# A change to a kernel

A Trainium2 kernel in raw Bass. Each change is traced through the code before it is run; then its result is given, and at the end why.

## The inputs

From the reference program:

~~~python
D_MODEL = 2048
BATCH = 1
SEQ = 256
DEPTH = 1
CTX_LEN = 256
GRID_W = 64
MIX_W = 2 * D_MODEL
SSD_W = MIX_W // 2
SSD_HEADS = 32
SSD_HEAD_DIM = SSD_W // SSD_HEADS
SSD_GROUPS = 8
SSD_STATE = 128
SSD_CHUNK = 128
CONV_W = 5
MLP_W = MIX_W - SSD_W
MLP_GROUPS = 16
MLP_GROUP_DIM = MLP_W // MLP_GROUPS
MLP_CHUNK = 128
GN = SSD_GROUPS * SSD_STATE
XBC_W = SSD_W + 2 * GN
DT_W = 2 * SSD_HEADS
IN_W = XBC_W + DT_W + SSD_W + 3 * MLP_W
EPS = 1e-6
DEPTH_2 = 2
N_EVEN = (DEPTH_2 + 1) // 2
N_ODD = DEPTH_2 // 2
A_HEAD_DIM = 64
A_HEADS = D_MODEL // 128
A_KV_HEADS = A_HEADS // 8
A_WIDTH = A_HEADS * A_HEAD_DIM
A_KV_WIDTH = A_KV_HEADS * A_HEAD_DIM
WINDOW = 128
A_BLOCK = 128
ROPE_THETA = 10000.0
B_HEAD_DIM = 128
B_HEADS = (D_MODEL // 2) // B_HEAD_DIM
B_WIDTH = B_HEADS * B_HEAD_DIM
B_CHUNK = 16
LB_FLOOR = 1e-30
C_HEAD_DIM = 128
C_HEADS = D_MODEL // C_HEAD_DIM
C_WIDTH = C_HEADS * C_HEAD_DIM
C_BLOCK = 128
EVEN_IN = sum(EVEN_SPLITS)
EVEN_MIX = A_WIDTH + B_WIDTH
def setup_inputs(seed=0):
    out = dict(first_inputs(seed))
    for name, value in second_inputs(seed + 1).items():
        if name != "x":
            out[name + "_2"] = value
    return out
def setup_inputs(seed=0):
    import zlib
    import numpy as np
    out = dict(_drawn_inputs(seed))
    spreads = {}
    factors = {'ctx': 4.622,
     'c_ctx': 4.426,
     'b_ada': 4.169,
     'g_post': 3.173,
     'conv_b': 8.0,
     'd_skip': 5.058,
     'g_ssd': 4.526,
     'g_v': 8.0,
     'b_s': 5.33,
     'g_mlp': 4.696,
     'ln_even_2': 4.652,
     'q_norm_a_2': 8.0,
     'k_norm_a_2': 8.0,
     'sinks_a_2': 7.825,
     'g_norm_b_2': 7.903,
     'ln_odd_2': 5.619}
    for name, (base, spread) in spreads.items():
        noise = np.random.default_rng([zlib.crc32(name.encode()), seed]).standard_normal(out[name].shape)
        drawn = base * np.exp(spread * noise) if base else spread * noise
        out[name] = __import__('jax').numpy.asarray(drawn.astype(out[name].dtype))
    for name, factor in factors.items():
        out[name] = (out[name] * factor).astype(out[name].dtype)
    return out
~~~

## The kernel

This version passes the check below. Parts that the changes do not touch are left out, as marked.

~~~python
import numpy as np
import concourse.bass as bass
from concourse import mybir
from contextlib import ExitStack
F32 = mybir.dt.float32
F32R = mybir.dt.float32r
ALU = mybir.AluOpType
ACT = mybir.ActivationFunctionType
AX = mybir.AxisListType
P = 128
D = 2048
KT = D // P
SEQ = 256
NT = SEQ // P
EPS = 1e-6
NCOL = 512
UPC = 8
# ... lines 18 to 44 left out
for _t, _rows in enumerate(VEC_TILES):
    _r = 0
# ... lines 47 to 57 left out
def constants():
# ... lines 59 to 75 left out
    return base, np.stack(lev, 1).astype(f).reshape(P, 8 * P)
PHASES = [
    ("B0", 1, "wide", 512), ("BD", 1, "pair", 320), ("B1", 1, "half", 256), ("X", 4, "wide", 512), ("C", 2, "feat", 512),
    ("V", 4, "tok", 512), ("U", 4, "tok", 512), ("M", 4, "tok", 512), ("S", 4, "tok", 512),
    ("O1", 8, "tok2", 512),
    ("BF0", 1, "feat", 512), ("BQ0", 1, "feat", 512), ("BF1", 1, "feat", 512), ("BQ1", 1, "feat", 512),
    ("AK", 1, "tok", 256), ("AQ", 2, "tok", 512), ("BI", 2, "tok", 512), ("BG", 2, "tok", 512), ("AG", 2, "tok", 512),
    ("O2", 4, "tok", 512),
# ... lines 84 to 100 stand in the diff
    return len([m for m in range(n + 1) if ada_slot(m) == ada_slot(n)])
X1_ORDER = [(0, 0), (0, 1), (1, 0), (1, 1), (0, 2), (1, 2), (0, 3), (1, 3)]
X1_DONE = [1 + max(n for n, (_, p) in enumerate(X1_ORDER) if p == q) for q in range(4)]
GATE_BEAT = [-13, -11, -9, -7, -3] + [19 + (19 * n) // 13 for n in range(27)]
O1_ORDER = [(0, 1), (1, 1), (0, 0), (1, 0), (2, 1), (3, 1), (2, 0), (3, 0)]
O1_LAST = {r: n for n, (r, g) in enumerate(O1_ORDER) if not g}
# ... lines 107 to 110 left out
def banks_of(ph, mode, j):
    if mode == "wide":
# ... lines 113 to 140 left out
def two_blocks_kernel(nc, ins, out):
    chunk0, c = {}, 0
    before, told = {}, {}
    uses, tells = [0] * 4, [0] * 4
    for name, n, mode, _ in PHASES:
# ... lines 146 to 164 left out
    def at(name, kb, shape, dt=F32):
        t = nc.alloc_sbuf_tensor_at(name, shape, dt, offset=base + int(kb * 1024))
        return t
    RAW = at("raw", 0, [P, 4, 2, NCOL])
    RAW7 = at("raw_first", 128, [P, RING, 4, 2, 256])
    RAW3 = at("raw_early", 48, [P, EARLY, 4, 2, 256])
    ada_raw = lambda n: RAW3[:, n] if n < EARLY else RAW7[:, ada_slot(n) - EARLY]
    WHI = at("w_hi", 16, [P, 4, 2, NCOL], F32R)
# ... lines 173 to 177 left out
    VT = at("vec_t", kb, [P, 4, P]); kb += 2
    BCS = at("bc_small", kb, [P, 160]); kb += 0.625
    kb += 0.5
    MOD = at("mod", kb, [P, 6, KT]); kb += 0.375
    ADAV = at("ada_v", kb, [P, 48, 2]); kb += 0.375
    STAT = at("stat", kb, [P, 64]); kb += 0.25
    DTV = at("dt", kb, [P, 4, 64]); kb += 1
    ACS = at("acs", kb, [P, 3, NT, 64]); kb += 1.5
    WCX = at("w_ctx", kb, [P, NT, 64]); kb += 0.5
    ART = at("acs_rows", kb, [64, SEQ]); kb += 1
    assert kb * 1024 + base <= nc.sbuf_usable_end, kb
# ... lines 189 to 195 stand in the diff
    ADP = at("ada_parts", 124, [P, 4, 2])
    IDD = at("ident_pair", 126.5, [P, 64])
    SC = at("c_wide", 190, [P, KT, 32])
# ... lines 199 to 214 left out
    T = at("t", 96, [P, NT, D])
# ... lines 216 to 235 left out
    GNC = at("g_norm_b_col", kb2 + 0.5625, [P, 1])
# ... lines 237 to 282 left out
    ACC = [nc.alloc_psum_tensor(f"acc{b}", [P, 512], F32) for b in range(4)]
    SB = [nc.alloc_psum_tensor(f"side{b}", [P, 512], F32) for b in range(4)]
    ctx = ExitStack()
    with ctx:
# ... lines 287 to 289 left out
        sc_ok, xss_ok, xsum_done = sem("sc_ok"), sem("xss_ok"), sem("xsum_done")
        w0_half, xrow_ok, xr_ok = sem("w0_half"), sem("xrow_ok"), sem("xr_ok")
        gate_in, gate_used, gac_in = [sem(f"gate_in{x}") for x in range(3)], sem("gate_used"), [sem(f"gac_in{x}") for x in range(2)]
        raw_in = [sem(f"raw_in{s}") for s in range(4)]
        ada_in, ada_used, hh_ok = [sem(f"ada_in{s}") for s in range(EARLY + RING)], sem("ada_used"), sem("hh_ok")
        hi_ready, lo_ready, unit_used = sem("hi_ready"), sem("lo_ready"), sem("unit_used")
        acc_done = [sem(f"acc_done{b}") for b in range(3)]
        acc_free = [sem(f"acc_free{b}") for b in range(4)]
        vec_ok, ada_done, ada_ok, mod_ok = sem("vec_ok"), sem("ada_done"), sem("ada_ok"), sem("mod_ok")
        pair_ok, zero_ok = sem("ident_pair_ok"), sem("zero_ok")
        h_ok = sem("h_ok")
# ... lines 301 to 316 left out
        nsq_ok, nrt_ok, rstd_ok = sem("norm_squares_ok"), sem("norm_root_ok"), sem("rstd_ok")
# ... lines 318 to 334 left out
        def full(eng, ph, j, b, i=0, step=1):
            if b == banks_of(ph, mode_of[ph], j)[-1]:
                last = 2 * UPC - 1 if ph == "B0" else (chunk0[ph] + j + 1) * UPC
                eng.wait_ge(unit_used, last if isinstance(i, int) and i == 0 else i * (step * UPC) + last)
            else:
                eng.wait_ge(acc_done[b], told[ph, j][b] + 1 + i)
        def ada_bank(e):
            return SB[0] if e == 1 else SB[3]
# ... lines 343 to 365 left out
        def split_steps(eng, one, ph, c, j, mid, evict, last=False, before_evict=3, start=3):
# ... lines 367 to 372 left out
            for u in range(before_evict):
                if not last:
                    one(c + 1, u, nn)
                if UPC + u in mid:
                    mid[UPC + u]()
            evict()
        @block.sync
        def _(sp):
            sp.dma_start(CON[:, 0:P], dram["const_a"][:, 0:P]).then_inc(con_in, 16)
            for i in range(4):
# ... lines 383 to 389 stand in the diff
                else:
                    if u >= 4:
                        sp.wait_ge(lo_ready, u - 3)
                    name, n = ("w_odd", 320) if u % 2 else ("w_even", NCOL)
                    sp.dma_start(RAW[:, u % 4, :, 0:n], dram[name][u // 2]).then_inc(raw_in[u % 4], 16)
            def load(ph, c, j, src, col, n, kt0=0, side=None):
                if not isinstance(c, int):
                    col = sp.snap(col)
                for u in range(UPC):
                    sp.wait_ge(lo_ready, c * UPC + u - 3)
                    k = (kt0 + 2 * u) % (w_of[src].shape[1])
                    sp.dma_start(RAW[:, u % 4, :, 0:n],
                                 w_of[src][:, k:k + 2, bass.ds(col, n)]).then_inc(raw_in[u % 4], 16)
# ... lines 403 to 426 left out
            def gate_load(b):
                for n in range(32):
                    if GATE_BEAT[n] == b:
# ... lines 430 to 433 left out
                        sp.dma_start(GS[:, n % 3].rearrange("p k n -> p (k n)"), dram["gate_units"][n]).then_inc(gate_in[n % 3], 16)
# ... lines 435 to 472 left out
        def _(pe):
            def passes(l, r):
                return ((l[0], r[0]), (l[0], r[1]), (l[1], r[0]))
            def unit(ph, c, u, pair, first, last, kt0=0, mode=None, turn=0, m=None, free={}, ts=range(NT), kks=range(2), mid={}):
# ... lines 477 to 480 left out
                done = []
                if mode in ("wide", "half", "pair"):
                    bank = SB[1:3] if mode == "pair" else ACC
                    for b in range(4 if mode == "wide" else 2):
                        if b in free:
                            pe.wait_ge(acc_free[b], free[b])
                        for kk in kks:
                            kt = 2 * u + kk
# ... lines 489 to 496 left out
                    if mode == "pair":
                        if m == 1:
                            pe.wait_ge(mod_ok, 2)
                        for kk in range(2):
                            kt = 2 * u + kk
# ... lines 502 to 506 left out
                        done = [(0, o)]
                elif mode == "feat":
                    for b4 in range(4):
                        b = 2 * pair + b4 // 2
                        for kk in range(2):
                            kt = 2 * u + kk
# ... lines 513 to 520 left out
                else:
                    for t in ts:
                        b = 2 * pair + t
                        for kk in range(2):
                            kt = (2 * u + kk + turn) % KT
# ... lines 526 to 537 left out
            def chunk(ph, c, j, i=0, hooks={}, kt0=0, first=True, last=True, pair=None, mode=None, turn=0, ahead={}, split=False):
                mode = mode_of[ph] if mode is None else mode
                pair = pair_of(ph, j) if pair is None else pair
                for u in range(4 if split else UPC):
# ... lines 542 to 553 left out
                    done = unit(ph, c, u, pair, first and u == 0, lastu, kt0, mode, turn, free=free)
                    done[-1][1].then_inc(unit_used, 1)
                    if u in hooks:
                        hooks[u]()
                if split:
                    for t in range(NT):
                        for u in range(4, UPC):
                            done = unit(ph, c, u, pair, False, u == UPC - 1, kt0, mode, turn, ts=(t,))
                            if t:
                                done[-1][1].then_inc(unit_used, 1)
                            if t == 0 and u in hooks:
# ... lines 565 to 609 stand in the diff
                if n >= 4:
                    pe.wait_ge(t_free, n - 3)
                elif cb == 0:
                    pe.wait_ge(dtc_ok, 1)
                elif cb < 3:
# ... lines 615 to 634 left out
            def cums():
# ... lines 636 to 643 left out
                for t, d, m0, m1 in ((0, 0, "gt", "one"), (1, 0, None, "gt"), (0, 1, "lt", None), (1, 1, "one", "lt")):
                    terms = [(m, s) for s, m in ((0, m0), (1, m1)) if m]
                    for x, (m, s) in enumerate(terms):
                        nc.tensor.matmul(SB[2][:, 128 + t * 64 + d * 32:128 + t * 64 + d * 32 + 32], con(m),
                                         a(2 + s, d * 32, d * 32 + 32), start=x == 0, stop=x == len(terms) - 1)
                for d, t, m0, m1 in ((0, 0, "le", None), (0, 1, "one", "le"), (1, 0, "ge", "one"), (1, 1, None, "ge")):
                    terms = [(m, s) for s, m in ((0, m0), (1, m1)) if m]
                    for x, (m, s) in enumerate(terms):
                        o = nc.tensor.matmul(SB[3][0:64, d * 256 + t * P:d * 256 + (t + 1) * P],
                                             A2[:, s], con(m),
                                             start=x == 0, stop=x == len(terms) - 1)
                o.then_inc(cums_done, 1)
# ... lines 656 to 662 stand in the diff
                o.then_inc(dt_turned, 1)
            hk = {1: turn_dt, 5: lambda: turn_ctx_b(0, 0), 7: lambda: turn_ctx_b(0, 1)}
            chunk("B1", chunk0["B1"], 0, hooks=hk)
            X0, C0 = chunk0["X"], chunk0["C"]
# ... lines 667 to 671 left out
            chunk("X", X0, 0, hooks=hk)
            chunk("X", X0 + 1, 1, hooks={
# ... lines 674 to 712 left out
            def ssd_y(g, r):
# ... lines 714 to 716 left out
                for t in range(NT):
                    for k in range(NT):
                        for c in (0, 64):
                            o = nc.tensor.matmul(SB[2][c:c + 64, t * 256 + r * HD:t * 256 + (r + 1) * HD],
                                                 MM[:, r % 2, k, t * P + c:t * P + c + 64],
                                                 XH[:, k, bass.ds(g * 256 + r * HD, HD)], start=k == 0, stop=k == NT - 1,
                                                 tile_position=(0, c))
# ... lines 724 to 746 left out
            def turn_half(src, ok, n_ok, x, k0, prior):
# ... lines 748 to 753 left out
                for k in range(2):
                    for t in range(NT):
                        kt = 2 * x + k
# ... lines 757 to 790 left out
            def att_level(hb, l):
# ... lines 792 to 801 left out
                for h in range(4):
# ... lines 803 to 806 left out
                    for k in range(NT):
# ... lines 808 to 812 left out
                        else:
                            o0 = (2 * h + k) * 64
                            for c in (0, 64):
                                o = nc.tensor.matmul(later(SB[2 * (n % 2)][c:c + 64, o0:o0 + 64], l),
                                                     KI[:, hb, h, k * P + c:k * P + c + 64],
                                                     right(QD[:, hb, h, sl], l), start=True, stop=True,
                                                     tile_position=(0, c))
# ... lines 820 to 837 left out
            def scores(i):
                banks = [side_bank(SIDE_USER["scores", 2 * i + y]) for y in range(2)]
                for y in range(2):
                    r = slice(64 * y, 64 * y + 64)
                    nc.tensor.matmul(banks[y][:, 0:P], QT[r, i, 0:P], KTT[r, i // 4, P:], start=True, stop=True,
                                     tile_position=(64 * y, 0))
                for y in range(2):
                    r = slice(64 * y, 64 * y + 64)
                    nc.tensor.matmul(banks[y][:, P:384], QT[r, i, P:], KTT[r, i // 4, :], start=True, stop=True,
                                     tile_position=(64 * y, 0)).then_inc(sc_done, 1)
# ... lines 848 to 925 left out
            def stick_scores(h):
# ... lines 927 to 932 left out
                nc.tensor.matmul(b[:, 256:384], k[:, P:], q[:, P:], start=False, stop=True,
                                 skip_group_check=True).then_inc(z_done, 1)
            def stick_sums(h):
# ... lines 936 to 939 left out
                for s in parts:
                    o = nc.tensor.matmul(b[:, 128:256], NEG3[:, 1, :], s[:, 256:384], start=False, stop=True,
                                         skip_group_check=True)
# ... lines 943 to 983 left out
            chunk("O3", C3 + 16, 0, kt0=KT, hooks=beats3(16),
                  ahead={u: (lambda u=u: pe.wait_ge(y2_lo, 16 + u + 1)) for u in range(UPC)})
# ... lines 986 to 988 left out
        def _(act):
            seq = Seq(act, act_seq)
            def hi(c, u, n):
                act.wait_ge(raw_in[u % 4], (c * 2 + (u // 4 + 1)) * 16)
                if not (isinstance(c, int) and c * UPC + u < 4):
                    act.wait_ge(unit_used, c * UPC + (u - 3))
                act.copy(WHI[:, u % 4, :, 0:n], RAW[:, u % 4, :, 0:n]).then_inc(hi_ready, 1)
            act.dma_start(VT[:, 0, 0:32], dram["vecs"][:, 0:32]).then_inc(con_in, 16)
            act.wait_ge(con_in, 32)
            act.activation(VT[:, 0, 0:32], VT[:, 0, 0:32], ACT.Silu).then_inc(vec_ok, 1)
            act.wait_ge(vec_ok, 1)
# ... lines 1000 to 1015 stand in the diff
                o.then_inc(hh_ok, 1)
            def z_out(z, bank):
                act.copy(grid(z)[:, :, 2:2 + GRID_W], rows(bank))
                act.copy(z[:, ZX + 2:ZX + 2 + SEQ], bank[:, SEQ:]).then_inc(z_ok, 1)
            def evict_pair():
                act.wait_ge(unit_used, 2 * UPC)
                for b in range(2):
                    z_out(ZB2[:, b, :], SB[1 + b])
                act.copy(DTC[:], SB[0][:]).then_inc(dtc_ok, 1)
            def evict_wide(n, c, i=0, ph="B0", j=0):
# ... lines 1026 to 1034 left out
            def evict_feat(n, ph, j):
                for b4 in range(4):
# ... lines 1037 to 1041 left out
                    act.copy(grid(ZB[:, b4])[:, :, 2:2 + GRID_W], rows(ACC[b][:, (b4 % 2) * SEQ:(b4 % 2 + 1) * SEQ])).then_inc(z_ok, 1)
# ... lines 1043 to 1060 left out
            def dt_exp():
                act.wait_ge(dtr_ok, 2)
                act.activation(AW[:, 1], AW[:, 1], ACT.Exp, scale=-1.0).then_inc(dte_ok, 1)
                act.activation(AW[:, 2, 0], BCS[:, 64:128], ACT.Exp)
                act.wait_ge(dte_ok, 1)
                act.activation(AW[:, 1], AW[:, 1], ACT.Ln, bias=1.0).then_inc(dtl_ok, 1)
            def cum_out():
                act.wait_ge(cums_done, 1)
                s = SB[2][:, 0:128].rearrange("p (t h) -> p t h", t=NT)
                act.copy(ACS[:, 0], s).then_inc(cums_ok, 1)
                act.activation(ACS[:, 1], s, ACT.Copy, scale=-1.0).then_inc(cums_ok, 1)
# ... lines 1072 to 1078 left out
            def states_out(k):
                act.wait_ge(st_done, k * 2 + 1)
                for d in range(2):
                    act.wait_ge(st_done, k * 2 + d + 1)
                    act.copy(ST[:, d, bass.ds(k * 512, 512)], SB[d][:]).then_inc(st_free, 1)
            H = lambda f, *a: (lambda: f(*a))
            def first_hi(m):
                act.wait_ge(raw_in[m % 4], (m // 4 + 1) * 16)
                if m >= 4:
                    act.wait_ge(unit_used, m - 3)
                n = 320 if m % 2 else NCOL
                act.copy(WHI[:, m % 4, :, 0:n], RAW[:, m % 4, :, 0:n]).then_inc(hi_ready, 1)
            c1 = chunk0["B1"]
# ... lines 1092 to 1105 stand in the diff
            act.wait_ge(zero_ok, 1)
            evict_wide(0, 0)
            for u in range(3):
# ... lines 1109 to 1112 left out
            X0, C0 = chunk0["X"], chunk0["C"]
            mid = {4 + cb: H(silu_b, 1, cb) for cb in range(4)}
            mid[3] = lambda: (silu_b(0, 2), dt_exp(), silu_b(0, 3))
            split_steps(act, hi, "X", X0, 0, mid, H(evict_wide, 8, X0, 0, "X", 0))
            split_steps(act, hi, "X", X0 + 1, 1, {3: cum_out, **{4 + cb: H(silu_x, 8 + cb, cb) for cb in range(4)}},
# ... lines 1118 to 1121 left out
                split_steps(act, hi, "X", i + (X0 + 2), 0, mid, H(evict_wide, i * 4 + 16, 0, i, "X", 2))
            def x_last(cb):
# ... lines 1124 to 1126 left out
                act.copy(XC[:, :, cb * P:(cb + 1) * P], s[:, 2:4]).then_inc(t_free, 1)
# ... lines 1128 to 1135 left out
            def v_out(j):
                for t in range(NT):
# ... lines 1138 to 1140 left out
                    act.activation(ACC[b][:], ACC[b][:], ACT.Square,
                                   accum_out=STAT[:, 16 + 4 * t + j:17 + 4 * t + j]).then_inc(v_ok, 1)
                    act.wait_ge(v_ok, 2 * j + t + 1)
                    act.sem_inc(acc_free[b], 1)
            def v_std():
                act.wait_ge(vstd_ok, 1)
                act.activation(STAT[:, 26:28], STAT[:, 24:26], ACT.Sqrt).then_inc(vstd_ok, 1)
# ... lines 1148 to 1172 left out
            def exps(g, r):
# ... lines 1174 to 1176 left out
                for d, k, o0, n in ((0, 0, 0, 256), (0, 1, 256, P), (1, 0, 640, P), (1, 1, 384, 256)):
                    o = act.activation(e[:, o0:o0 + n], e[:, o0:o0 + n], ACT.Exp,
                                       bias=ACS[:, 1, k, bass.ds(g * 4 + (32 * d + r), 1)])
# ... lines 1180 to 1209 left out
            split_steps(act, hi, "S", cS, 0, ssd_mid(6), H(gate_out, "S", 0, 0, 8))
            split_steps(act, hi, "S", cS + 1, 1, ssd_mid(7), H(gate_out, "S", 1, 0, 10))
# ... lines 1212 to 1224 left out
            def half_hi(dst, gname, x, k0):
                act.wait_ge(h_turned, 8 * k0 + x + 1)
                for k in range(2):
                    kt = 2 * x + k
                    act.activation(dst[:, kt, :], SB[x % 4][:, k * SEQ:(k + 1) * SEQ], ACT.Copy,
                                   scale=vec(gname, kt)).then_inc(h_hi, 1)
# ... lines 1231 to 1237 left out
            split_steps(act, hi, "S", cS + 2, 2, {3: H(squares, T, t_ok, 8, 32, tsq_ok),
                                                  5: lambda: (root(tstd_ok, 40), y_squares(0))},
                        H(gate_out, "S", 2, 0, 12))
# ... lines 1241 to 1244 left out
            split_steps(act, hi, "S", cS + 3, 3, mid, H(gate_out, "S", 3, 0, 14))
# ... lines 1246 to 1257 left out
            def o_out(r, ts=range(NT)):
                for t in ts:
# ... lines 1260 to 1263 left out
                    act.activation(DUMP[:], ACC[b][:], ACT.Square,
                                   accum_out=STAT[:, 16 + 4 * t + r:17 + 4 * t + r]).then_inc(osq_ok, 1)
# ... lines 1266 to 1274 left out
            def o_root(t):
                act.wait_ge(ostd_ok, 2 * t + 1)
                act.activation(STAT[:, 58 + t:59 + t], STAT[:, 56 + t:57 + t], ACT.Sqrt).then_inc(ostd_ok, 1)
# ... lines 1278 to 1284 left out
            def in_squares(L, q):
                for t in range(NT):
                    act.wait_ge(x_ok, 8 + 2 * q + t + 1 if L else X1_DONE[q])
                    n = 8 * L + 2 * q + t
                    act.wait_ge(nsq_ok, n + 4)
# ... lines 1290 to 1296 stand in the diff
            for x in range(4):
                first_half(x)
            hi(C2, 4, NCOL)
# ... lines 1300 to 1313 left out
            def bf_out(hb):
                for y in range(2):
                    act.wait_ge(fs_ok, 4 * hb + y + 1)
                    half = lambda T_: T_[:, hb, 2 * y:2 * y + 2, :].rearrange("p h t -> p (h t)")
# ... lines 1318 to 1330 left out
            def att_wide(hb):
                n = hb * 9 + 8
                act.wait_ge(at_done, n + 1)
                act.copy(AT8[:, hb], SB[2 * (n % 2)][:].rearrange("p (h q) -> p h q", h=4)).then_inc(aw_ok, 1)
            def ak_out():
                for t in range(NT):
# ... lines 1337 to 1339 left out
                    act.activation(AV[:, t, :], ACC[b][:, 128:256], ACT.Copy, scale=ST3[:, 12 + t:13 + t]).then_inc(aq_ok, 1)
                    act.wait_ge(aq_ok, t + 1)
                    act.sem_inc(acc_free[b], 1)
            def tok_out(ph, j, dst, s, n):
                for t in range(NT):
                    b = 2 * pair_of(ph, j) + t
                    acc_wait(ph, j, b)
                    act.activation(dst[:, t, j * NCOL:(j + 1) * NCOL], ACC[b][:], ACT.Copy,
                                   scale=ST3[:, 12 + t:13 + t]).then_inc(s, 1)
# ... lines 1349 to 1401 left out
            def y_hi(x):
# ... lines 1403 to 1405 left out
                act.activation(HHI[:, 1, k0:k0 + 2, :], b, ACT.Copy,
                               scale=GNC[:, 0:1] if x < 4 else 1.0).then_inc(y2_hi, 1)
# ... lines 1408 to 1497 left out
            def gate3(j):
                for t in range(NT):
# ... lines 1500 to 1503 left out
                    act.activation(SG3[:, t], ACC[b][:], ACT.Silu, scale=ST3[:, 12 + t:13 + t]).then_inc(gate_ok, 1)
# ... lines 1505 to 1532 left out
        def _(dve):
            seq = Seq(dve, dve_seq)
            def lo(c, u, n):
                dve.wait_ge(hi_ready, c * UPC + (u + 1))
                dve.tensor_tensor(WLO[:, u % 4, :, 0:n], RAW[:, u % 4, :, 0:n],
                                  WHI[:, u % 4, :, 0:n].bitcast(F32), ALU.subtract).then_inc(lo_ready, 1)
            dve.sem_inc(gate_free, 2)
            dve.memset(SC[:, :, 2:32], 0.0).then_inc(sc_ok, 1)
            dve.memset(ONE[:], 1.0)
            dve.memset(STAT[:, 63:64], EPS).then_inc(sc_ok, 1)
# ... lines 1543 to 1582 stand in the diff
                seq(o)
            def gate_mac(n):
                dve.wait_ge(gate_in[n % 3], (n // 3 + 2) * 16)
                q = n // 8
# ... lines 1587 to 1590 left out
                for kk in range(2):
                    o = dve.scalar_tensor_tensor(GAC[:, q % 2], GS[:, n % 3, kk, :], vec("c", 2 * (n % 8) + kk), GAC[:, q % 2],
                                                 ALU.mult, ALU.add)
# ... lines 1594 to 1619 left out
            def halve(kt):
                dve.wait_ge(hh_ok, kt + 1)
                f = HF[:, kt % 2, :].rearrange("p (a t) -> p a t", a=2)
# ... lines 1623 to 1631 stand in the diff
                                  ALU.subtract).then_inc(lo_ready if kk else w0_half, 1)
            dve.wait_ge(w0_half, 1)
            w0_lo(0)
            mod(0)
            def first_lo(m):
                if m % 2 == 0:
                    lo(m // UPC, m % UPC, NCOL)
                    return
                dve.wait_ge(hi_ready, m + 1)
                sub = lambda dst, a: dve.tensor_tensor(dst, RAW[:, m % 4, :, a], WHI[:, m % 4, :, a].bitcast(F32), ALU.subtract)
                sub(WLO[:, m % 4, :, 0:256], slice(0, 256))
                sub(WHI[:, m % 4, :, 320:384], slice(256, 320)).then_inc(lo_ready, 1)
            x_mod(0)
# ... lines 1645 to 1673 stand in the diff
                lo(c1, u, ncol_of["B1"])
            def conv(n, blk, cb, ctx=True):
                dve.wait_ge(z_ok, n + 1)
# ... lines 1677 to 1680 left out
                w = lambda k: (VT[:, 2, bass.ds(blk + 32 * k, 1)] if k < 4 else VT[:, 3, bass.ds(blk, 1)])
                z, v = ZB2[:, cb, :] if isinstance(n, int) and 4 <= n < 8 else ZB[:, cb, :], CV[:, cb, :]
                end = CW if ctx else ZX - 4
                seq(dve.tensor_scalar(v[:, 0:end], z[:, 2:2 + end], w(2), VT[:, 1, bass.ds(blk + 48, 1)], ALU.mult, ALU.add))
                for k in (0, 1, 3):
                    seq(dve.scalar_tensor_tensor(v[:, 0:end], z[:, k:k + end], w(k), v[:, 0:end], ALU.mult, ALU.add))
                dve.scalar_tensor_tensor(v[:, 0:end], z[:, 4:4 + end], w(4), v[:, 0:end], ALU.mult, ALU.add).then_inc(conv_ok, 1)
# ... lines 1688 to 1707 left out
            def dt_bias():
                dve.wait_ge(dt_turned, 1)
                dve.wait_ge(bc_in, 64)
                dve.tensor_tensor(AW[:, 0], SB[3][:, 0:256].rearrange("p (t h) -> p t h", t=4),
                                  BCS[:, 0:64].unsqueeze(1).to_broadcast([P, 4, 64]), ALU.add).then_inc(dtr_ok, 1)
                dve.wait_ge(dtr_ok, 1)
                dve.scalar_tensor_tensor(AW[:, 1], AW[:, 0], -1.0, AW[:, 0], ALU.mult, ALU.max).then_inc(dtr_ok, 1)
            def dt_soft():
# ... lines 1716 to 1719 left out
                dve.tensor_tensor(AW[:, 3], DTV[:], AW[:, 2, 0].unsqueeze(1).to_broadcast([P, 4, 64]), ALU.mult).then_inc(a_ok, 1)
# ... lines 1721 to 1736 left out
            split_steps(dve, lo, "X", X0, 0, mid, lambda: None)
# ... lines 1738 to 1746 left out
            split_steps(dve, lo, "X", X0 + 1, 1, mid, lambda: None)
# ... lines 1748 to 1751 left out
                split_steps(dve, lo, "X", i + (X0 + 2), 0, mid, lambda: None)
# ... lines 1753 to 1837 left out
            split_steps(dve, lo, "S", cS, 0, ssd_mid(6), H(gated, Y, "S", 0, 8, yg_ok))
            split_steps(dve, lo, "S", cS + 1, 1, ssd_mid(7), H(gated, Y, "S", 1, 10, yg_ok))
# ... lines 1840 to 1844 left out
            def half_lo(dst, hi_t, gname, x, k0):
                for k in range(2):
                    kt = 2 * x + k
# ... lines 1848 to 1850 left out
            split_steps(dve, lo, "S", cS + 2, 2, gate_beats(-2, {5: t_norm}), H(gated, Y, "S", 2, 12, yg_ok))
            mid = gate_beats(-1, {u: H(half_lo, GLO, GHI, "g_mlp", u - 3, 0) for u in range(3, 11)})
            split_steps(dve, lo, "S", cS + 3, 3, mid, H(gated, Y, "S", 3, 14, yg_ok))
# ... lines 1854 to 1858 left out
            for t in range(NT):
                dve.tensor_scalar(Y[:, t], Y[:, t], STAT[:, 54 + t:55 + t], None, ALU.mult).then_inc(yn_ok, 1)
# ... lines 1861 to 1875 left out
            def o_part(r, ts=range(NT)):
                for t in ts:
# ... lines 1878 to 1881 left out
                    if r < 2:
                        dve.tensor_copy(O[:, t, s], ACC[b][:]).then_inc(o_ok, 1)
                    else:
                        dve.wait_ge(gg_ok, r + 1)
                        dve.tensor_tensor(O[:, t, s], ACC[b][:], GG[:, s], ALU.mult).then_inc(o_ok, 1)
# ... lines 1887 to 1895 left out
            def o_mean(t):
                dve.wait_ge(osq_ok, 7 + t)
                seq(dve.tensor_reduce(STAT[:, 56 + t:57 + t], STAT[:, 16 + 4 * t:20 + 4 * t], AX.X, ALU.add))
                dve.tensor_scalar(STAT[:, 56 + t:57 + t], STAT[:, 56 + t:57 + t], 1.0 / D, EPS, ALU.mult,
                                  ALU.add).then_inc(ostd_ok, 1)
            def o_invert(t):
                dve.wait_ge(ostd_ok, 2 * t + 2)
                seq(dve.reciprocal(STAT[:, 58 + t:59 + t], STAT[:, 58 + t:59 + t]))
            def x_part(n):
                t, q = X1_ORDER[n]
                s_ = slice(q * NCOL, (q + 1) * NCOL)
                dve.scalar_tensor_tensor(X1[:, t, s_], O[:, t, s_], STAT[:, 58 + t:59 + t], XR[:, t, s_],
                                         ALU.mult, ALU.add).then_inc(x_ok, 1)
            def rstd(L):
# ... lines 1910 to 1916 stand in the diff
                seq(dve.tensor_copy(RB[:], SB[3][:, 0:SEQ]))
            twice = RB[:].unsqueeze(1).to_broadcast([P, 2, SEQ])
            C2 = chunk0["BF0"]
# ... lines 1920 to 2330 left out
def column_layouts(inputs):
    lay = np.ascontiguousarray
    get = lambda n: np.asarray(inputs[n])
    cols = lambda a: a.reshape(-1, P).T
    conv = get("conv_w")[0].reshape(-1, P)
    of = {n: get(n) for _t in VEC_TILES for n, _ in _t if not n.startswith("conv_w")}
    of["conv_w0"], of["conv_w1"] = conv[0:128], conv[128:160]
    vecs = np.zeros((P, 4, P), np.float32)
    for n, (t, r, k) in VEC.items():
        vecs[:, t, r:r + k] = cols(of[n])
    bias = np.zeros((4, P, NCOL), np.float32)
    bias[:, 0] = get("b_ada").reshape(-1)[2 * D:].reshape(4, NCOL)
    x = np.stack([get("x")[0], get("ctx")[0]]).transpose(0, 2, 1).reshape(2, 2, 8, P, SEQ).transpose(0, 1, 3, 2, 4)
    return {"vecs": vecs.reshape(P, 4 * P), "gate_bias": bias, "x_cols": lay(x).reshape(4, P, 8 * SEQ),
# ... lines 2345 to 2355 stand in the diff
    from concourse.bass_utils import run_bass_kernel_spmd
    nc = bacc.Bacc("TRN2", target_bir_lowering=False, num_devices=1)
    const_a, const_b = constants()
# ... lines 2359 to 2361 left out
    arrays |= unit_layouts(np.asarray(inputs["w_ada"])[0], np.asarray(inputs["w_in"])[0])
    ins = {name: nc.dram_tensor(f"in_{name}", a.shape, mybir.dt.from_np(a.dtype), kind="ExternalInput").ap()
           for name, a in arrays.items()}
    out = nc.dram_tensor("out_x", (1, SEQ, D), F32, kind="ExternalOutput").ap()
# ... lines 2366 to 2368 left out
~~~

## The check

Each version is built for the chip and then run in the instruction-level simulator with its race detector on. The run must end, and the outputs must be finite and agree with the reference within bounds. A version can fail by a data race, a semaphore race, a deadlock, NaN or inf, wrong values, a read of memory that it has not written, or a refusal by the build. The simulator fills memory that was never written with NaN and refuses most reads of bytes that still belong to an earlier tile.

## Change 1, to the kernel above

~~~diff
--- before.py
+++ after.py
@@ -84,17 +84,15 @@
     ("CQ0", 1, "feat", 512), ("CK0", 1, "feat", 512), ("CV0", 1, "tok", 512),
     ("CR", 9, "quad", 512), ("CG", 4, "tok", 512), ("O3", 4, "tok", 512),
 ]
-AW4 = 4
-PREFIX = [("ada", 0, v) for v in range(AW4)]
-PREFIX += [("cols", 0, 0), ("ada", 1, 0), ("half", 0, 0), ("ada", 1, 1), ("ada", 1, 2), ("w", 0, 0), ("ada", 1, 3), ("cols", 1, 0), ("w", 0, 1)]
-for _e in range(2, UPC - 1):
-    PREFIX += [("ada", _e, v) for v in range(AW4)] + [("w", 0, 2 * _e - 2), ("cols", _e, 0), ("w", 0, 2 * _e - 1)]
-PREFIX += [("ada", UPC - 1, v) for v in range(AW4)] + [("w", 0, m) for m in range(12, 16)]
-LOADS = [x for x in PREFIX if x[0] == "ada"]
-for _m in range(16):
-    _at = len([x for x in PREFIX[:PREFIX.index(("w", 0, _m))] if x[0] in ("ada", "w")])
-    LOADS.insert(max(AW4, _at - (4 if _m < 14 else 0)), ("w", 0, _m))
-EARLY, RING = 3, 7
+ROUNDS = 9
+ada_kts = lambda r: (r,) if r < 2 else (2 * r - 2, 2 * r - 1)
+ada_first = lambda r: 2 * r if r < 2 else 4 * r - 4
+ada_units = lambda r: 2 if r < 2 else 4
+LOADS = []
+for _r in range(ROUNDS):
+    LOADS += [("ada", _r, v) for v in range(ada_units(_r))]
+    LOADS += [("w", 0, m) for m in ((_r,) if _r < 2 else (2 * _r - 2, 2 * _r - 1))]
+EARLY, RING = 2, 7
 def ada_slot(n):
     return n if n < EARLY else EARLY + (n - EARLY) % RING
 def ada_uses(n):
@@ -189,7 +187,7 @@
     con = lambda n, r=P: CON[0:r, CAT[n]:CAT[n] + dict(CONST)[n]]
     vec = lambda n, k, w=1: VT[:, VEC[n][0], VEC[n][1] + k:VEC[n][1] + k + w]
     XT = at("x_T", 80, [P, 2, KT, SEQ])
-    SQX = [at("x_squares_a", 112, [P, 8, SEQ]), at("x_squares_b", 72, [P, 8, SEQ])]
+    SQX = [at(f"x_squares_{i}", kb_, [P, 8, SEQ]) for i, kb_ in enumerate((112, 72, 24, 40))]
     ONE = at("ones", 186, [P, P])
     RBX = at("x_rstd_rows", 184, [P, 2, SEQ])
     ADR = at("ada_rows", 120, [P, 2, NCOL])
@@ -383,7 +381,7 @@
                 sp.dma_start(XT[:, i // 2, i % 2 * 8:i % 2 * 8 + 8, :].rearrange("p k t -> p (k t)"), dram["x_cols"][i]).then_inc(xt_in[i], 16)
             for kind, e, u in LOADS:
                 if kind == "ada":
-                    n = AW4 * e + u
+                    n = ada_first(e) + u
                     if n >= EARLY + RING:
                         sp.wait_ge(ada_used, n - RING + 1)
                     sp.dma_start(ada_raw(n).rearrange("p j h n -> p (j h n)"), dram["ada_units"][n]).then_inc(ada_in[ada_slot(n)], 16)
@@ -565,45 +563,65 @@
                                 hooks[u]()
             pe.wait_ge(con_in, 32)
             def ada(e, v):
-                n = AW4 * e + v
+                n = ada_first(e) + v
                 if v == 0 and e >= 2:
                     pe.wait_ge(mod_ok, e if e > 2 else 1)
                 if n == 0:
                     pe.wait_ge(sc_ok, 3)
                 pe.wait_ge(ada_in[ada_slot(n)], ada_uses(n) * 16)
-                for j in range(4):
-                    o = nc.tensor.matmul(ada_bank(e)[32 * j:32 * j + 32, :], SC[:, 4 * v + j, :], ada_raw(n)[:, j],
-                                         start=v == 0, stop=v == AW4 - 1, tile_position=(0, 32 * j))
+                wide = 4 * len(ada_kts(e))
+                w = ada_raw(n).rearrange("p j h n -> p (j h n)").rearrange("p (j n) -> p j n", n=64 * wide)
+                nj = 32 // wide
+                for j in range(nj):
+                    o = nc.tensor.matmul(ada_bank(e)[32 * (j % 4):32 * (j % 4) + 32, 0:64 * wide], SC[:, nj * v + j, :], w[:, j],
+                                         start=v == 0 and j < 4, stop=v == ada_units(e) - 1 and j >= nj - 4,
+                                         tile_position=(0, 32 * (j % 4)))
                 o.then_inc(ada_used, 1)
             def ada_turn(e):
                 pe.wait_ge(ada_ok, e + 1)
-                for k in range(4):
+                for k in range(2 * len(ada_kts(e))):
                     o = nc.tensor.transpose(ada_bank(e)[:, k * P:(k + 1) * P], ADR[:, e % 2, k * P:(k + 1) * P], con("ident"))
                 o.then_inc(ada_done, 1)
             def x_sums(i):
                 pe.wait_ge(xss_ok, i + 1)
-                for k in range(4):
-                    o = nc.tensor.matmul(ACC[1][:, i // 2 * SEQ:(i // 2 + 1) * SEQ], ONE[:], SQX[i % 2][:, k, :],
-                                         start=i == 0 and k == 0, stop=i % 2 == 1 and k == 3, skip_group_check=True)
+                for k in range(2):
+                    o = nc.tensor.matmul(ACC[1 + i // 2][:, 0:SEQ], ONE[:], SQX[i][:, k, :],
+                                         start=i % 2 == 0 and k == 0, stop=i % 2 == 1 and k == 1)
                 o.then_inc(xsum_done, 1)
+            def early(m, kks=range(2), mid={}):
+                pe.wait_ge(h_ok, m // 2 * 2 + kks[-1] + 1)
+                done = unit("BD" if m % 2 else "B0", 0, m // 2, 0, m == 1 or kks[0] == 0 and m == 0, m >= 14, m=m, kks=kks, mid=mid)
+                if kks[-1]:
+                    done[-1][1].then_inc(unit_used, 1)
             for i in range(4):
                 x_sums(i)
-            for kind, r, u in PREFIX:
-                if kind == "ada":
-                    ada(r, u)
-                elif kind == "cols":
-                    ada_turn(r)
-                elif kind == "half":
-                    pe.wait_ge(xrow_ok, 1)
-                    pe.wait_ge(w0_half, 2)
-                    pe.wait_ge(h_ok, 1)
-                    unit("B0", 0, 0, 0, True, False, m=0, kks=(0,))
-                else:
-                    pe.wait_ge(h_ok, u // 2 * 2 + 2)
-                    kks = (1,) if u == 0 else range(2)
-                    mid = {0: lambda: ada_turn(UPC - 1)} if u == 12 else {}
-                    done = unit("BD" if u % 2 else "B0", 0, u // 2, 0, u == 1, u >= 14, m=u, kks=kks, mid=mid)
-                    done[-1][1].then_inc(unit_used, 1)
+            ada(0, 0)
+            ada(0, 1)
+            ada_turn(0)
+            pe.wait_ge(xrow_ok, 2)
+            pe.wait_ge(w0_half, 2)
+            early(0, (0,))
+            ada(1, 0)
+            ada(1, 1)
+            ada_turn(1)
+            ada(2, 0)
+            early(0, (1,))
+            for v in range(1, 4):
+                ada(2, v)
+            ada_turn(2)
+            early(1)
+            early(2, mid={1: lambda: (ada(3, 0), ada(3, 1))})
+            ada(3, 2)
+            ada(3, 3)
+            early(3, mid={0: lambda: ada_turn(3)})
+            for r in range(4, ROUNDS):
+                for v in range(3):
+                    ada(r, v)
+                early(2 * r - 4, mid={0: lambda: ada(r, 3)})
+                ada_turn(r)
+                early(2 * r - 3)
+            early(14)
+            early(15)
             def turn_ctx_b(k, cb):
                 n = 4 * k + cb
                 pe.wait_ge(silu_ok, n + 1)
@@ -656,7 +674,7 @@
             def turn_dt():
                 pe.wait_ge(bc_in, 64)
                 pe.wait_ge(dtc_ok, 1)
-                pe.wait_ge(mod_ok, 8)
+                pe.wait_ge(mod_ok, ROUNDS)
                 pe.wait_ge(pair_ok, 1)
                 for t in range(4):
                     o = nc.tensor.matmul(SB[3][:, t * 64:(t + 1) * 64], DTC[:, t * P:(t + 1) * P], IDD[:], start=True, stop=True)
@@ -1000,16 +1018,13 @@
             act.copy(SC[:, :, 0:2], VT[:, 0, 0:32].rearrange("p (s k) -> p k s", s=2)).then_inc(sc_ok, 1)
             def x_squares(i):
                 act.wait_ge(xt_in[i], 16)
-                if i >= 2:
-                    act.wait_ge(xsum_done, i - 1)
-                act.activation(SQX[i % 2][:], XT[:, i // 2, i % 2 * 8:i % 2 * 8 + 8, :], ACT.Square).then_inc(nsq_ok, 1)
-            def x_root():
-                act.wait_ge(xsum_done, 4)
-                act.activation(RBX[:].rearrange("p a t -> p (a t)"), ACC[1][:], ACT.Sqrt, scale=1.0 / D,
-                               bias=STAT[:, 63:64]).then_inc(nrt_ok, 1)
+                act.activation(SQX[i][:], XT[:, i // 2, i % 2 * 8:i % 2 * 8 + 8, :], ACT.Square).then_inc(nsq_ok, 1)
+            def x_root(a):
+                act.wait_ge(xsum_done, 2 * a + 2)
+                act.activation(RBX[:, a, :], ACC[1 + a][:, 0:SEQ], ACT.Sqrt, scale=1.0 / D, bias=STAT[:, 63:64]).then_inc(nrt_ok, 1)
             def modulate(kt):
                 act.wait_ge(xr_ok, kt + 1)
-                act.wait_ge(mod_ok, kt // 2 + 1)
+                act.wait_ge(mod_ok, kt // 2 + 2 if kt > 1 else kt + 1)
                 for a in range(2):
                     o = act.activation(HHI[:, a, kt, :], XT[:, a, kt, :], ACT.Identity, scale=MOD[:, a, kt:kt + 1],
                                        bias=MOD[:, 2 + a, kt:kt + 1])
@@ -1092,14 +1107,16 @@
             act.activation(STAT[:, 62:63], con("ident")[:, 0:1], ACT.Sqrt)
             for i in range(4):
                 x_squares(i)
-            x_root()
-            for e in range(UPC):
-                if e:
-                    first_hi(2 * e)
-                else:
-                    act.wait_ge(raw_in[0], 16)
-                    act.copy(WHI[:, 0, 0, :], RAW[:, 0, 0, :]).then_inc(w0_half, 1)
-                    act.copy(WHI[:, 0, 1, :], RAW[:, 0, 1, :]).then_inc(hi_ready, 1)
+            x_root(0)
+            x_root(1)
+            act.wait_ge(raw_in[0], 16)
+            act.copy(WHI[:, 0, 0, :], RAW[:, 0, 0, :]).then_inc(w0_half, 1)
+            act.copy(WHI[:, 0, 1, :], RAW[:, 0, 1, :]).then_inc(hi_ready, 1)
+            modulate(0)
+            first_hi(1)
+            modulate(1)
+            for e in range(1, UPC):
+                first_hi(2 * e)
                 modulate(2 * e)
                 modulate(2 * e + 1)
                 first_hi(2 * e + 1)
@@ -1290,7 +1307,7 @@
                     act.activation(D3[:], X1[:, t, q * NCOL:(q + 1) * NCOL], ACT.Square,
                                    accum_out=ST3[:, 4 * t + q:4 * t + q + 1]).then_inc(nsq_ok, 1)
             def in_root(L):
-                act.wait_ge(nrt_ok, 2 * L + 2)
+                act.wait_ge(nrt_ok, 2 * L + 3)
                 act.activation(ST3[:, 10:12], ST3[:, 8:10], ACT.Sqrt).then_inc(nrt_ok, 1)
             first_half = lambda x: half_hi(HHI[:, 0], "ln_even_2", x, 2)
             hi(C2, 3, NCOL)
@@ -1543,40 +1560,43 @@
             dve.wait_ge(con_in, 32)
             dve.tensor_tensor(IDD[:], con("ident")[:, 0:64], con("ident")[:, 64:128], ALU.add).then_inc(pair_ok, 1)
             def ada_out(e):
-                dve.wait_ge(ada_used, AW4 * e + AW4)
+                dve.wait_ge(ada_used, ada_first(e) + ada_units(e))
                 if e >= 2:
                     dve.wait_ge(ada_done, e - 1)
-                dve.tensor_copy(ADR[:, e % 2, :], ada_bank(e)[:]).then_inc(ada_ok, 1)
+                n = 2 * P * len(ada_kts(e))
+                dve.tensor_copy(ADR[:, e % 2, 0:n], ada_bank(e)[:, 0:n]).then_inc(ada_ok, 1)
             def mod(e):
                 dve.wait_ge(ada_done, e + 1)
                 if e == 0:
                     dve.wait_ge(vec_in, 32)
-                strips = ada_bank(e)[:].rearrange("p (k j r) -> p k r j", k=4, j=4)[:, :, 0:2, :]
-                seq(dve.tensor_reduce(ADP[:], strips, AX.X, ALU.add))
-                for h, b in ((0, 2 * e), (2, 16 + 2 * e)):
-                    o = dve.tensor_tensor(ADAV[:, b:b + 2], ADP[:, h:h + 2],
-                                          VT[:, 1, b:b + 2].unsqueeze(2).to_broadcast([P, 2, 2]), ALU.add)
+                n, kt0 = len(ada_kts(e)), ada_kts(e)[0]
+                strips = ada_bank(e)[:, 0:2 * n * P].rearrange("p (k j r) -> p k r j", k=2 * n, j=4)[:, :, 0:2, :]
+                seq(dve.tensor_reduce(ADP[:, 0:2 * n], strips, AX.X, ALU.add))
+                for h, b in ((0, kt0), (n, 16 + kt0)):
+                    o = dve.tensor_tensor(ADAV[:, b:b + n], ADP[:, h:h + n],
+                                          VT[:, 1, b:b + n].unsqueeze(2).to_broadcast([P, n, 2]), ALU.add)
                 seq(o)
-                k = slice(2 * e, 2 * e + 2)
+                k = slice(kt0, kt0 + n)
                 for s in range(2):
                     dve.tensor_copy(MOD[:, 2 + s, k], ADAV[:, k, s])
-                    o = dve.scalar_tensor_tensor(MOD[:, s, k], ADAV[:, 16 + 2 * e:18 + 2 * e, s], 1.0,
-                                                 vec("g_pre", 2 * e, 2), ALU.add, ALU.mult)
+                    o = dve.scalar_tensor_tensor(MOD[:, s, k], ADAV[:, 16 + kt0:16 + kt0 + n, s], 1.0,
+                                                 vec("g_pre", kt0, n), ALU.add, ALU.mult)
                 o.then_inc(mod_ok, 1)
             def x_reduce(i):
                 dve.wait_ge(nsq_ok, i + 1)
-                q = SQX[i % 2]
-                dve.tensor_tensor(q[:, 0:4], q[:, 0:4], q[:, 4:8], ALU.add).then_inc(xss_ok, 1)
-            def x_invert():
-                dve.wait_ge(nrt_ok, 1)
-                dve.reciprocal(RBX[:], RBX[:]).then_inc(xrow_ok, 1)
+                q = SQX[i]
+                seq(dve.tensor_tensor(q[:, 0:4], q[:, 0:4], q[:, 4:8], ALU.add))
+                dve.tensor_tensor(q[:, 0:2], q[:, 0:2], q[:, 2:4], ALU.add).then_inc(xss_ok, 1)
+            def x_invert(a):
+                dve.wait_ge(nrt_ok, a + 1)
+                dve.reciprocal(RBX[:, a, :], RBX[:, a, :]).then_inc(xrow_ok, 1)
             def x_scale(kt):
                 if kt == 0:
-                    dve.wait_ge(xrow_ok, 1)
+                    dve.wait_ge(xrow_ok, 2)
                 dve.tensor_tensor(XT[:, :, kt, :], XT[:, :, kt, :], RBX[:], ALU.mult).then_inc(xr_ok, 1)
             def x_mod(kt):
                 dve.wait_ge(xr_ok, kt + 1)
-                dve.wait_ge(mod_ok, kt // 2 + 1)
+                dve.wait_ge(mod_ok, kt // 2 + 2 if kt > 1 else kt + 1)
                 for a in range(2):
                     o = dve.tensor_scalar(HF[:, kt % 2, a * SEQ:(a + 1) * SEQ], XT[:, a, kt, :], MOD[:, a, kt:kt + 1],
                                           MOD[:, 2 + a, kt:kt + 1], ALU.mult, ALU.add)
@@ -1623,9 +1643,9 @@
                 dve.tensor_tensor(HLO[:, :, kt, :], f, HHI[:, :, kt, :].bitcast(F32), ALU.subtract).then_inc(h_ok, 1)
             for i in range(4):
                 x_reduce(i)
-            x_invert()
+            x_invert(0)
+            x_invert(1)
             x_scale(0)
-            x_scale(1)
             ada_out(0)
             def w0_lo(kk):
                 dve.tensor_tensor(WLO[:, 0, kk, :], RAW[:, 0, kk, :], WHI[:, 0, kk, :].bitcast(F32),
@@ -1645,29 +1665,26 @@
             halve(0)
             dve.wait_ge(hi_ready, 1)
             w0_lo(1)
+            x_scale(1)
+            first_lo(1)
+            ada_out(1)
+            mod(1)
             x_mod(1)
             halve(1)
             x_scale(2)
             x_scale(3)
-            first_lo(1)
-            for e in range(1, UPC - 1):
-                ada_out(e)
-                if e > 1:
-                    first_lo(2 * e - 1)
-                mod(e)
-                x_scale(2 * e + 2)
-                x_scale(2 * e + 3)
-                for kt in (2 * e, 2 * e + 1):
+            for p in range(1, UPC):
+                if p > 1:
+                    first_lo(2 * p - 1)
+                ada_out(p + 1)
+                mod(p + 1)
+                if p < 7:
+                    x_scale(2 * p + 2)
+                    x_scale(2 * p + 3)
+                for kt in (2 * p, 2 * p + 1):
                     x_mod(kt)
                     halve(kt)
-                first_lo(2 * e)
-            ada_out(7)
-            mod(7)
-            first_lo(13)
-            for kt in (14, 15):
-                x_mod(kt)
-                halve(kt)
-            first_lo(14)
+                first_lo(2 * p)
             first_lo(15)
             c1 = chunk0["B1"]
             for u in range(3):
@@ -1910,7 +1927,7 @@
                 dve.wait_ge(nsq_ok, 8 * L + 12)
                 seq(dve.tensor_reduce(ST3[:, 14:16], ST3[:, 0:8].rearrange("p (t q) -> p t q", t=NT), AX.X, ALU.add))
                 dve.tensor_scalar(ST3[:, 8:10], ST3[:, 14:16], 1.0 / D, EPS, ALU.mult, ALU.add).then_inc(nrt_ok, 1)
-                dve.wait_ge(nrt_ok, 2 * L + 3)
+                dve.wait_ge(nrt_ok, 2 * L + 4)
                 dve.reciprocal(ST3[:, 12:14], ST3[:, 10:12]).then_inc(rstd_ok, 1)
             def rstd_rows(L):
                 dve.wait_ge(rb_done, L + 1)
@@ -2345,11 +2362,12 @@
             "w_s_cols": lay(get("w_s")[0].transpose(2, 0, 1)).reshape(P, MLP_G * P)}
 def unit_layouts(w_ada, w_in):
     lay = np.ascontiguousarray
-    ada = w_ada[:, :2 * D].reshape(AW4, 4, P, 2, UPC, 256).transpose(4, 0, 2, 1, 3, 5)
+    ada = w_ada[:, :2 * D].reshape(4, 4, P, 2, UPC, 256).transpose(4, 0, 2, 1, 3, 5).reshape(32, P, 2048)
+    ada[0:4] = w_ada[:, :2 * D].reshape(2, 8, P, 2, KT, P)[:, :, :, :, 0:2].transpose(4, 0, 2, 1, 3, 5).reshape(4, P, 2048)
     gate = w_ada[:, 2 * D:].reshape(UPC, 2, P, 4, NCOL).transpose(3, 0, 2, 1, 4)
     first = w_in.reshape(UPC, 2, P, IN_W).transpose(0, 2, 1, 3)
     odd = np.concatenate([first[..., SSD_W + NCOL:SSD_W + NCOL + 256], first[..., XBC_W:XBC_W + DT_W]], -1)
-    return {"ada_units": lay(ada).reshape(UPC * AW4, P, 2048), "gate_units": lay(gate).reshape(32, P, 2 * NCOL),
+    return {"ada_units": lay(ada), "gate_units": lay(gate).reshape(32, P, 2 * NCOL),
             "w_even": lay(first[..., SSD_W:SSD_W + NCOL]), "w_odd": lay(odd)}
 def kernel(**inputs):
     import concourse.bacc as bacc
~~~

### Trace

**Step 1. The hunks in order.**
- Tables: `PREFIX`/`AW4` go. `ROUNDS = 9`, `ada_kts`, `ada_first`, `ada_units` and a new `LOADS` come in. `EARLY` goes from 3 to 2.
- `SQX`: four 8 KiB buffers at 112, 72, 24 and 40 KiB.
- SP: unit number `n = ada_first(e) + u`.
- PE: `ada`, `ada_turn`, `x_sums`, a new `early` and a hand-written order. Banks of `ada`, `ada_turn` and `x_sums`: SB[0], SB[3], ACC[1], ACC[2].
- `turn_dt` waits `mod_ok` for 9.
- ACT: `x_squares` loses its wait, `x_root` is split in two, the `modulate` wait and the prefix order change, and `in_root` counts go up by one.
- DVE: `ada_out`, `mod`, `x_reduce`, `x_invert`, the waits and the prefix order change, and `rstd` goes up by one.
- Host: `ada[0:4]` is repacked.

**Step 2. Rounds and units.** `ada_first` gives 0, 2, 4, 8, 12, ..., 28 and `ada_units` gives 2, 2, 4, ..., 4, so there are 32 units, none skipped. Tiles are (0), (1), (2,3), ..., (14,15). The w loads are 0, 1, then pairs up to 14, 15 in round 8: sixteen in all. Slots: n = 0, 1 are early and n = 2..8 use ring places 0..6. Unit 9 reuses unit 2's place and waits `ada_used` for 9-7+1 = 3, which means units 0..2 are consumed. Unit 31 waits for 25, so unit 24 is consumed. PE runs the units in ascending order, so the counts mean what they say.

**Step 3. Host packing against `ada`.** For n ≥ 4 the block is (pair, v, P, j, h, 256), and n = 4 is pair 1, tiles 2 and 3, which round 2 wants. For `ada[0:4]`, rows split as (2, 8, P) and columns as (2, 16, 128). The transpose gives (kt, v, P, j8, h, 128), and 8*2*128 = 2048. `wide` is 4, so `w` is [P, 8, 256] and `SC[:, 8*v + j]` spans 0..15. For wide rounds `w` is [P, 4, 512] with index 4*v + j. Both match. The reshape of a transposed array is a copy, so the assignment is legal.

**Step 4. Accumulation flags.** Narrow round: `start=v == 0 and j < 4` starts once in each of the four 32-partition quadrants. j = 4..7 returns to the same quadrants without start and adds. Stop falls on v = 1, j = 4..7. The Trainium skill's PSUM page says first_mm clears the bank only on the quadrants written, so the four starts do not disturb each other. The next round in SB[3] starts again in every quadrant. The output is 32 partitions by 256 or 512 fp32, at most one bank.

**Step 5. `mod` shapes.** n = 1: `strips` takes 256 columns as k=2, j=4, r=32, and the reduce gives [P, 2, 2] into `ADP[:, 0:2]`. Index 0 is the shift and index 1 the scale, as `h` = 0 and n = 1 pick. n = 2: shifts 0, 1 and scales 2, 3. Bias columns kt0 and 16+kt0 and `g_pre` from kt0 agree. All 16 tiles of MOD are written. `ada_turn` transposes 2 or 4 blocks, exactly what ADR received.

**Step 6. Do the new squares buffers hit live bytes?** SQX[2] is 24..32 KiB, WHI slots 2 and 3 (WHI is 16..32). Its last reader is PE in `x_sums(2)`. ACT's first write there is `first_hi(2)`, after `x_root(1)` waited `xsum_done` for 4. SQX[3] is 40..48 KiB. WLO's offset is not printed. If it lies there, DVE first writes a weight after `x_invert(1)` saw `nrt_ok` 2, which follows the same four sums. RAW3 now ends at 64 and RAW ends at 16. The removed `xsum_done` wait guarded a reuse that no longer exists.

**Step 7. The sums.** `x_reduce` folds 8 to 4 under `seq`, then 4 to 2. PE adds k = 0, 1 of i = 0, 1 in ACC[1] and of i = 2, 3 in ACC[2], each with one start and one stop. ACT reads ACC[1] after count 2 while PE may write ACC[2], a different bank. Could B0 overwrite ACC[1] or ACC[2] too soon? PE waits `xrow_ok` for 2, which follows both roots. `x_scale(0)` also waits 2, covering both rows of RBX.

**Step 8. `nrt_ok` later.** It is 2 after the prefix. `rstd(0)` makes 3, `in_root(0)` waits 3 and makes 4, and `rstd` waits 4. For L = 1 the numbers are 5 and 6. `nsq_ok` still gets four increments.

**Step 9. First trips across the engines.** DVE: `ada_out(0)` at `ada_used` 2, `w0_lo(0)`, `mod(0)` after turn 0, `x_mod(0)`, `halve(0)` gives `h_ok` 1. PE passes `early(0, (0,))` with no `unit_used`, does units 2 and 3 in SB[0] and waits `ada_ok` 2. DVE reaches `ada_out(1)` after `first_lo(1)`, whose `hi_ready` 2 comes from ACT's `first_hi(1)`, placed before `modulate(1)`; that avoids a cycle. `mod(1)` gives `mod_ok` 2 and `halve(1)` gives `h_ok` 2. PE's `ada(2, 0)` waits `mod_ok` 1, so SB[3] has been read. `early(0, (1,))` follows, then units 5..7.
DVE `ada_out(2)` needs `ada_used` 8 and `ada_done` 1, both met. `mod(2)` makes `mod_ok` 3, as kt 2 and 3 ask (2//2+2). `early(1)` waits `mod_ok` 2 before dt goes into SB[0], so round 1 has been read.

**Step 10. Round 3.** `early(2)` needs `h_ok` 4 and, presumably, `lo_ready` 3; DVE gives both at the end of p = 1. Inside it `ada(3, 0)` waits `mod_ok` 3. DVE does `first_lo(3)`, then `ada_out(3)` at 12. `early(3)` passes its weight wait and runs `ada_turn(3)` at `ada_ok` 4. This is mid key 0 in "pair" mode. The mid handling is in left-out lines; only wide mode used it before, though the printed `for b` loop is shared by both modes. If it were skipped, `mod(3)` would stall.

**Step 11. Middle and last.** r = 4: `mod_ok` 4, then `early(4)` with `h_ok` 6 (`halve(5)`, p = 2) and `first_lo(4)`. Units 12..15 load at `ada_used` 6..9. w6 and w7 wait `lo_ready` 3 and 4. `first_hi(6)` waits `unit_used` 3. No cycle. r = 8: `ada(8, 0)` waits `mod_ok` 8, and `early(12)` needs `h_ok` 14, from p = 6. `ada_out(8)` waits `ada_done` 7, so ADR half 0 is free. At p = 7 no scale is asked for; tiles 14 and 15 were scaled at p = 6. `mod(8)` makes 9, which `turn_dt` waits for before writing SB[3].

**Step 12. The early raw area.** HHI's offset is left out. If it overlays 48 KiB upward, `modulate(0)` waits `mod_ok` 1, which covers exactly units 0 and 1, the only early ones left at 48..64.

**Step 13. Weighing.** No printed line leads to a fault. The riskiest new access is the squares at 24 and 40 KiB inside the weight area, closed by `act.wait_ge(xsum_done, 2 * a + 2)` before any weight copy. What remains open is the mid call in pair mode and unseen offsets or names. The forecast is a pass, with a hang as the next likeliest outcome.

Verdict before the run: it passes the check (chance of passing: 84 in 100).

### Result

The version passed the check. It also gave the right result on a Trainium2 chip.

## Why change 1 passed

A near version failed with a data race:

~~~text
RaceCondition: Single-core race (core 0)
WRITE(h_hi_54) without proper synchronization with prior op WRITE(raw_early_51) that updates ada_in2 to 16, but this WRITE only waited on ada_in2 >= 0. The prior op is SDMA packets on HWDGE queue of SP (qSPDynamicHW) engines 0,1,2,3,4,5,6,7,8,9,10,11,12,13,14,15 (#8 on engine 0).
Prior Instruction I-170 :  SP DMACopy out=[dt.float32@raw_early_51_set+4096:[[6144, 128], [1, 2048]]] in=[dt.float32@in_ada_units_set+524288:[[2048, 128], [1, 2048]]] queue=qSPDynamicHW mode=Copy oob_is_err=True cce_op=AluOpType.bypass single_packet=False ant_dge_precooked=True  update:S[ada_in2]+=16
[cut]
~~~

From that version to this one:

~~~diff
--- before.py
+++ after.py
@@ -93,5 +93,5 @@
     LOADS += [("ada", _r, v) for v in range(ada_units(_r))]
     LOADS += [("w", 0, m) for m in ((_r,) if _r < 2 else (2 * _r - 2, 2 * _r - 1))]
-EARLY, RING = 3, 7
+EARLY, RING = 2, 7
 def ada_slot(n):
     return n if n < EARLY else EARLY + (n - EARLY) % RING
~~~

The tightest place is the early staging area. `RAW3` stands at 48 KiB with 8 KiB per unit, and `modulate(0)` writes `HHI` after `act.wait_ge(mod_ok, kt // 2 + 2 if kt > 1 else kt + 1)`, which is `mod_ok` 1. Round 0 now has `ada_units(0)` = 2, so that value proves only units 0 and 1 consumed. With `EARLY, RING = 2, 7`, exactly those two lie in `RAW3`; unit 2 goes to `RAW7` at 128 KiB.

The near version had `EARLY` 3. Its message names the load of `in_ada_units` at 524288, which is 2 times 128 times 2048, so unit 2, into `raw_early` at element 4096, 64 to 72 KiB. The `h_hi` write had waited on `ada_in2 >= 0`. Unit 2 opens round 1, behind `mod_ok` 2, so nothing ordered its DMA before that write. The `HHI` offset is not printed; the message shows the overlap, and the pair is likely `modulate(0)`.

The kernel before the change kept three early units safely: `AW4` was 4, so `mod_ok` 1 covered units 0 to 3.

The rule comes from the code and message: a wait protects reused bytes only if its count covers every unit there. The DMA page adds that only the full 16 means landed.

The trace in hindsight. Step 12 decided it: `mod_ok` 1 "covers exactly units 0 and 1", the only units left in `RAW3`. That is the place where the near version broke. Step 13 ranked the squares buffers as riskiest instead, although their closing wait holds. Step 12 rested on the left-out `HHI` offset, step 6 on the unseen `WLO` offset, and step 10 on left-out lines for the mid call in pair mode. The result settles that `ada_turn(3)` is run there, and shows no race at the unseen offsets in this build. The chip run gave the right result as well.

To carry over. When a change makes the first round consume fewer staged units, recount how many units the first wait before reuse of the staging bytes really covers, and compare that with how many units are placed there.
